# A change to a kernel

A Trainium2 kernel in raw Bass for eight cores. Each change is traced through the code before it is run; then its result is given, and at the end why.

## The inputs

From the reference program:

~~~python
D_MODEL = 1024
BATCH = 16
SEQ = 2048
DEPTH = 1
LRU_WIDTH = D_MODEL
LRU_BLOCKS = 8
LRU_BLOCK_DIM = LRU_WIDTH // LRU_BLOCKS
CONV_WIDTH = 4
LRU_C = 8.0
HG_WIDTH = D_MODEL
HG_EXPAND = 128
HG_HEADS = HG_WIDTH // HG_EXPAND
HG_HEAD_V = HG_WIDTH // HG_HEADS
CHUNK = 64
HG_SCALE = HG_EXPAND ** -0.5
N_BRANCH = 2
EPS = 1e-6
IN_COLS = 2 * LRU_WIDTH + 4 * HG_WIDTH + N_BRANCH * D_MODEL
SPLITS = [LRU_WIDTH, 2 * LRU_WIDTH, 2 * LRU_WIDTH + HG_WIDTH, 2 * LRU_WIDTH + 2 * HG_WIDTH,
          2 * LRU_WIDTH + 3 * HG_WIDTH, 2 * LRU_WIDTH + 4 * HG_WIDTH]
kernel_name = "hybrid_hawk_hgrn2_gated_block"
def setup_inputs(seed: int = 0) -> dict:
    key = jax.random.key(seed)
    ks = jax.random.split(key, 20)
    f32 = jnp.float32
    nrm = lambda k, shape, scale: jax.random.normal(k, shape, f32) * scale
    x = jax.random.normal(ks[0], (BATCH, SEQ, D_MODEL), f32)
    w_in = nrm(ks[1], (DEPTH, D_MODEL, IN_COLS), D_MODEL ** -0.5)
    b_merge = nrm(ks[2], (DEPTH, N_BRANCH * D_MODEL), 0.01)
    conv_w = nrm(ks[3], (DEPTH, CONV_WIDTH, LRU_WIDTH), CONV_WIDTH ** -0.5)
    conv_b = nrm(ks[4], (DEPTH, LRU_WIDTH), 0.01)
    rg_wx = nrm(ks[5], (DEPTH, LRU_BLOCKS, LRU_BLOCK_DIM, LRU_BLOCK_DIM), LRU_BLOCK_DIM ** -0.5)
    rg_bx = nrm(ks[6], (DEPTH, LRU_BLOCKS, LRU_BLOCK_DIM), 0.01)
    rg_wa = nrm(ks[7], (DEPTH, LRU_BLOCKS, LRU_BLOCK_DIM, LRU_BLOCK_DIM), LRU_BLOCK_DIM ** -0.5)
    rg_ba = nrm(ks[8], (DEPTH, LRU_BLOCKS, LRU_BLOCK_DIM), 0.01)
    u = jax.random.uniform(ks[9], (DEPTH, LRU_WIDTH), f32, minval=0.9, maxval=0.999)
    a0 = u ** (1.0 / LRU_C)
    rg_lambda = jnp.log(a0) - jnp.log1p(-a0)
    hg_lb_logits = nrm(ks[10], (DEPTH + 1, HG_WIDTH), 0.1)
    hg_norm_g = 1.0 + nrm(ks[11], (DEPTH, HG_HEAD_V), 0.05)
    proj_a = nrm(ks[12], (DEPTH, LRU_WIDTH, D_MODEL), LRU_WIDTH ** -0.5)
    proj_b = nrm(ks[13], (DEPTH, HG_WIDTH, D_MODEL), HG_WIDTH ** -0.5)
    w_out = nrm(ks[14], (DEPTH, D_MODEL, D_MODEL), D_MODEL ** -0.5)
    norm_g = 1.0 + nrm(ks[15], (DEPTH, D_MODEL), 0.05)
    final_norm_g = 1.0 + nrm(ks[16], (D_MODEL,), 0.05)
    return {"x": x, "w_in": w_in, "b_merge": b_merge, "conv_w": conv_w, "conv_b": conv_b,
            "rg_wx": rg_wx, "rg_bx": rg_bx, "rg_wa": rg_wa, "rg_ba": rg_ba, "rg_lambda": rg_lambda,
            "hg_lb_logits": hg_lb_logits, "hg_norm_g": hg_norm_g, "proj_a": proj_a, "proj_b": proj_b,
            "w_out": w_out, "norm_g": norm_g, "final_norm_g": final_norm_g}
~~~

## The kernel

This version passes the check below. Parts that the changes do not touch are left out, as marked.

~~~python
import numpy as np
import concourse.bass as bass
import concourse.mybir as mybir
from concourse.bass_utils import run_bass_kernel_spmd
F32 = mybir.dt.float32
BF16 = mybir.dt.bfloat16
AF = mybir.ActivationFunctionType
ALU = mybir.AluOpType
D = 1024
SEQ = 2048
NB = 2
TT = 512
NT = SEQ // TT
NTILES = NB * NT
NCH = 8
EPS = 1e-6
LRU_C = 8.0
HG_SCALE = 128.0 ** -0.5
NSLOT = 14
RESIDENT = 8
XLAT = 8000.0
GATES0 = (4, 4, 4, 4)
I1_FIRST = 2
LAST_X = [(NTILES - 1, 2), (NTILES - 1, 3)]
RAWQ = []
RAWF = []
FIRST_GATES = [("gma", 0, e) for e in range(8)] + [("gmb", 0, e) for e in range(8)]
AB = 3000.0
BD0 = 0.43
LOOK = 14
FB = 90000.0
LN_HALF = -0.6931471805599453
P_NG = 0
P_CW = 8
P_CB = 40
P_BX = 48
P_BA = 56
P_LAM = 64
P_L0 = 72
P_L1 = 80
P_HG = 88
P_BM = 89
NPAR = 105
W_IN_COLS = {"xa": 0, "ga": 1024, "q": 2048, "f": 3072, "i": 4096, "gb": 5120, "gma": 6144, "gmb": 7168}
FM = ["xa", "q", "f", "ga", "gb", "gma", "gmb", "pa", "pb"]
TM = ["i", "wo"]
PIECES = [(n, m) for n in FM for m in range(8)] + [(n, e) for n in TM for e in range(8)]
PIDX = {ne: k for k, ne in enumerate(PIECES)}
NP = len(PIECES)
RESIDENT_PIECES = [PIDX["i", e] for e in range(4)] + [PIDX["wo", e] for e in range(RESIDENT - 4)]
PLAN = (3, 3, 0, 4, 2, 4, 3, 1, 4, 2, 3, 4, 3, 4, 2, 3)
STORE = {k: PLAN[n % len(PLAN)] for n, k in enumerate(k for k in range(NP) if k not in RESIDENT_PIECES)}
ENGINES = ("pe", "act", "dve", "pool", "sp")
T_SIG, T_SILU, T_LE = 1, 2, 3
class Buf:
    __slots__ = ("name", "last_w", "readers")
    def __init__(self, name):
        self.name = name
        self.last_w = None
        self.readers = []
class Bank:
    __slots__ = ("name", "last_w", "readers", "users", "left", "phys", "index", "free_at", "pool")
    def __init__(self, pool):
        self.name = "bank"
        self.pool = pool
        self.index = 0
        self.last_w = None
        self.readers = []
        self.users = []
        self.left = 0
        self.phys = None
        self.free_at = 0.0
    @property
    def f32(self):
        return self.phys[:, :]
    @property
    def b16(self):
        return self.phys[:, :].bitcast(BF16)
class Fixed(Buf):
    __slots__ = ("phys",)
    def __init__(self, phys, name):
        Buf.__init__(self, name)
        self.phys = phys
class Op:
    __slots__ = ("eng", "fn", "deps", "order", "succ", "dma_sem", "nbytes", "sig", "need_sig", "cost", "table",
                 "key", "npred", "ready", "end", "seq", "bias", "banks", "chain", "takes", "lat")
    def __init__(self, eng, fn, dma_sem, cost, table, nbytes, bias, seq):
        self.eng = eng
        self.fn = fn
# ... lines 90 to 92 left out
        self.dma_sem = dma_sem
        self.nbytes = nbytes
        self.sig = None
        self.need_sig = False
        self.cost = cost
# ... lines 98 to 108 left out
class Prog:
    HOP = {"pe": 270.0, "act": 220.0, "dve": 180.0, "pool": 150.0, "sp": 100.0}
    OWN = {"pe": 0.0, "act": 200.0, "dve": 180.0, "pool": 150.0, "sp": 0.0}
    DMA_LAT = 2000.0
    DMA_RATE = 308.0
    TABLE = 1300.0
    TABLE_PEN = 9000.0
    TABLE_IDLE = 300.0
    LE_BATCH = 2500.0
    LE_HOLD = 0.0
    def __init__(self, pools):
        self.all = []
        self.pools = pools
        self.ops = {e: [] for e in ENGINES}
        self.chains = {}
    def emit(self, eng, fn, reads=(), writes=(), dma_sem=None, cost=100.0, table=0, nbytes=0, bias=0.0, chain=None, after=(), lat=0.0):
        op = Op(eng, fn, dma_sem, cost, table, nbytes, bias, len(self.all))
        op.lat = lat
        deps = {}
        for b in reads:
            if b.last_w is not None:
                deps[id(b.last_w)] = b.last_w
        for b in writes:
            if b.last_w is not None:
                deps[id(b.last_w)] = b.last_w
            for r in b.readers:
                deps[id(r)] = r
        for d in after:
            deps[id(d)] = d
        for d in deps.values():
            if d.eng == "pe" and eng == "pe":
                op.order.append(d)
            else:
                op.deps.append(d)
                d.need_sig = True
        op.chain = chain
        if chain is not None:
            prev = self.chains.get(chain)
            if prev is not None and id(prev) not in deps:
                op.order.append(prev)
            self.chains[chain] = op
        for b in reads:
            b.readers.append(op)
        for b in writes:
            b.last_w = op
            b.readers = []
        for b in list(reads) + list(writes):
            if isinstance(b, Bank):
                if not b.users:
                    op.takes = b
                b.users.append(op)
                op.banks.append(b)
        if dma_sem is not None:
            op.need_sig = True
        self.all.append(op)
        return op
    def hop(self, a, b):
        if a.dma_sem is not None:
            return 60.0
        if a.eng == b.eng:
            return self.OWN[a.eng]
        return self.HOP[a.eng]
    def arrange(self):
# ... lines 172 to 185 left out
        for p, l in seq.items():
            k = len(self.pools[p])
            for n in range(len(l) - k):
                for u in l[n].users:
                    if u.eng != "pe" and u is not l[n].users[0]:
                        virt[id(u)] = l[n + k].users[0]
        for op in reversed(self.all):
            own = op.cost if op.dma_sem is None else self.DMA_LAT + op.lat + op.nbytes / self.DMA_RATE
            after = 0.0
            for s, lag in op.succ:
# ... lines 196 to 215 left out
        def starts(o):
            if o.takes is not None:
                l = idle[o.takes.pool]
                if not l:
                    return None
                return max(o.ready, min(i[0] for i in l))
            return o.ready
        def pick(e):
# ... lines 224 to 234 left out
            stay = [(v, o) for v, o in c if not o.table or o.table == table]
            move = [(v, o) for v, o in c if o.table and o.table != table]
            if move and table != T_LE and move[0][1].bias < FB:
                first = min(v for v, o in move)
                if sum(o.cost for v, o in move if v <= max(first, now) + 100.0) < self.LE_BATCH:
# ... lines 240 to 247 left out
            if s0 is None:
                return t1, s1
            if t0 <= t1 + self.TABLE_IDLE and not (s1.key < s0.key - self.TABLE_PEN and t1 <= t0):
                return t0, s0
            return t1, s1
        while left:
            best = None
            for e in ENGINES:
                got = pick(e)
                if got is not None and (best is None or got[0] < best[0]):
                    best = (got[0], e, got[1])
            t, e, op = best
# ... lines 260 to 274 left out
            start = t
            if op.table and op.table != table:
                start += self.TABLE
                table = op.table
            free[e] = start + op.cost
            if op.dma_sem is not None:
                took = op.nbytes / self.DMA_RATE
                now = start + op.cost
                dma_free = max(dma_free, now) + took
                if e == "sp":
                    sp_free = max(sp_free, now) + min(2 * took, dma_free - now)
                    op.end = min(sp_free, dma_free) + self.DMA_LAT + op.lat
# ... lines 287 to 304 left out
    def finalize(self, nc, block, engine_sems, out_ops):
# ... lines 306 to 323 left out
        def run(e, engobj):
            waited = {}
            for op in self.ops[e]:
# ... lines 327 to 337 left out
                if op.sig is not None:
                    ins.then_inc(op.sig[0], op.sig[2])
            if e == "sp":
                for sem, val in finals.values():
                    engobj.wait_ge(sem, val)
        @block.tensor
        def _(eng):
            run("pe", eng)
        @block.scalar
        def _(eng):
            run("act", eng)
        @block.vector
        def _(eng):
            run("dve", eng)
        @block.gpsimd
        def _(eng):
            run("pool", eng)
        @block.sync
        def _(eng):
            run("sp", eng)
class Ring:
    def __init__(self, tiles, name):
        self.tiles = tiles
        self.bufs = [Buf("%s%d" % (name, i)) for i in range(len(tiles))]
        self.n = 0
    def take(self):
        i = self.n % len(self.tiles)
        self.n += 1
        return self.tiles[i], self.bufs[i], i
def build_nc():
    nc = bass.Bass("TRN2", target_bir_lowering=False)
    dram = {}
    dram["x"] = nc.dram_tensor("x", [NB * SEQ, D], F32, kind="ExternalInput").ap()
    dram["xt"] = nc.dram_tensor("xt", [NTILES, 128, NCH, TT], F32, kind="ExternalInput").ap()
    dram["wpk"] = nc.dram_tensor("wpk", [NP, 128, 1024], F32, kind="ExternalInput").ap()
    dram["rg_wx"] = nc.dram_tensor("rg_wx", [128, 8, 128], F32, kind="ExternalInput").ap()
    dram["rg_wa"] = nc.dram_tensor("rg_wa", [128, 8, 128], F32, kind="ExternalInput").ap()
    dram["params"] = nc.dram_tensor("params", [128, NPAR], F32, kind="ExternalInput").ap()
    dram["fng"] = nc.dram_tensor("fng", [128, D], F32, kind="ExternalInput").ap()
    dram["consts"] = nc.dram_tensor("consts", [128, 256], F32, kind="ExternalInput").ap()
    dram["y"] = nc.dram_tensor("y", [NB * SEQ, D], F32, kind="ExternalOutput").ap()
    dram["wbf"] = nc.dram_tensor("wbf", [NP, 128, 1024], BF16, kind="Internal").ap()
    _build(nc, dram)
    return nc
def _build(nc, dram):
    from contextlib import ExitStack
    with ExitStack() as es:
        def sb(name, shape, dt):
            return es.enter_context(nc.sbuf_tensor(name, shape, dt))
        def sem(name):
            return es.enter_context(nc.semaphore(name))
        def ring(name, n, shape, dt):
            return Ring([sb("%s%d" % (name, i), shape, dt) for i in range(n)], name)
        PS = [es.enter_context(nc.psum_tensor("PS%d" % i, [128, 512], F32)) for i in range(8)]
        WS = [sb("WS%d" % i, [128, 1024], BF16) for i in range(NSLOT)]
        WR = [sb("WR%d" % i, [128, 1024], BF16) for i in range(RESIDENT)]
        P = Prog({"d": PS[0:4], "b": PS[4:5], "s": PS[5:8], "w": WS})
        engine_sems = {e: sem("s_" + e) for e in ENGINES}
        PAR = sb("PAR", [128, NPAR], F32)
        DP = sb("DP", [128, 88], F32)
        FNG = sb("FNG", [128, D], F32)
        IDB = sb("IDB", [128, 128], BF16)
        IDF = sb("IDF", [128, 128], F32)
        ONF = sb("ONF", [128, 128], F32)
        KEEP = sb("KEEP", [128, TT], BF16)
        NHALF = sb("NHALF", [128, 4], F32)
        EPSC = sb("EPSC", [128, 1], F32)
        MSK = sb("MSK", [128, 128], BF16)
        SMALL = sb("SMALL", [128, 48], F32)
        G3 = sb("G3", [128, 8, 4], F32)
        BREF = sb("BREF", [128, 8, 9], F32)
        HST = sb("HST", [128, 8], F32)
        HALO = sb("HALO", [128, 8, 3], F32)
        TST = sb("TST", [128, 8, 128], F32)
        WX = sb("WXb", [128, 8, 128], BF16)
        WA = sb("WAb", [128, 8, 128], BF16)
        RB = sb("RB", [128, TT], F32)
        HT = [sb("HT%d" % i, [128, NCH, TT], BF16) for i in range(2)]
        SG = sb("SG", [128, 8, TT], BF16)
        GA = sb("GA", [128, 8, TT], BF16)
        GB = sb("GB", [128, 8, TT], BF16)
        SGB = [sb("SGB%d" % i, [128, 8, TT], BF16) for i in range(2)]
        VV = sb("VV", [128, 4, D], BF16)
# ... lines 421 to 439 left out
        r_EP = ring("EP", 3, [128, TT], BF16)
        def bl(name, n):
            return [Buf("%s%d" % (name, i)) for i in range(n)]
        b_PAR, b_DP, b_FNG = Buf("PAR"), Buf("DP"), Buf("FNG")
        b_IDB, b_RB, b_WX, b_WA = Buf("IDB"), Buf("RB"), Buf("WX"), Buf("WA")
        b_EPSC, b_ONF, b_NH, b_IDF, b_MSK, b_KEEP = bl("K", 6)
        b_HT = [bl("HT%d_" % i, NCH) for i in range(2)]
        b_SG, b_GA, b_GB = bl("SG", 8), bl("GA", 8), bl("GB", 8)
        b_SGB = [bl("SGB%d_" % i, 8) for i in range(2)]
        b_VV = [bl("VV%d_" % n, 2) for n in range(4)]
        b_HST, b_HALO = bl("HST", 8), bl("HALO", 8)
        b_TST, b_G3, b_BREF = bl("TST", 8), bl("G3", 8), bl("BREF", 8)
        b_SMX, b_SMF, b_SMH, b_SML = Buf("SMX"), bl("SMF", 4), bl("SMH", 4), [bl("SML%d" % i, 2) for i in range(2)]
        s_c = [sem("ld_c%d" % i) for i in range(5)]
        s_ws = [[sem("ws%d_%d" % (q, i)) for i in range(NSLOT)] for q in range(3)]
        s_wr = [sem("wr%d" % i) for i in range(RESIDENT)]
        s_xf = [sem("xf%d" % i) for i in range(4)]
        s_xr = [sem("ld_x%d" % i) for i in range(4)]
        s_st = [sem("st_y%d" % i) for i in range(4)]
        s_ht = [sem("ld_h%d" % i) for i in range(2)]
        s_xl = [sem("ld_xl%d" % i) for i in range(2)]
        s_last = [sem("st_l%d" % i) for i in range(4)]
        out_ops = []
        par = lambda col: PAR[:, col:col + 1]
        dp = lambda col: DP[:, col:col + 1]
        def act(fn, reads, writes, cost, table=0, bias=0.0):
            return P.emit("act", fn, reads, writes, cost=cost, table=table, bias=bias, chain="tab" if table and bias < FB else None)
        def dve(fn, reads, writes, cost, bias=0.0):
            return P.emit("dve", fn, reads, writes, cost=cost, bias=bias)
        def pool(fn, reads, writes, cost, bias=0.0):
            return P.emit("pool", fn, reads, writes, cost=cost, bias=bias)
        CST = TST[:, 0:2, :].rearrange("p a b -> p (a b)")
        b_cst = b_TST[0:2]
        xv = dram["x"].rearrange("(n j p) d -> n j p d", j=4, p=128)
        yv = dram["y"].rearrange("(n j p) d -> n j p d", j=4, p=128)
        XF = []
        FIRST = []
        def rsqrt_small(c0, w, n, bs, bias=0.0):
            pool(lambda e: e.tensor_scalar(SMALL[:, c0:c0 + w], SMALL[:, c0:c0 + w], 1.0 / n, EPS, ALU.mult, ALU.add), [bs], [bs], 300.0, bias=bias)
            pool(lambda e: e.tensor_tensor(SMALL[:, c0:c0 + w], SMALL[:, c0:c0 + w], NHALF[:, 0:w], ALU.pow), [bs, b_NH], [bs], 160.0 + 220.0 * w, bias=bias)
            return SMALL[:, c0:c0 + w]
        def x_load(tile, j, after=()):
            T, b, i = r_XR.take()
            P.emit("sp", lambda e: e.dma_start(out=T[:, :], in_=xv[tile, j]), writes=[b], dma_sem=s_xr[i], cost=450.0, nbytes=1 << 19, after=after, lat=XLAT if tile < 4 else 2000.0)
            return T, b, i
        def ht_load(tile):
            p = tile % 2
            after = [P.chains["dense"]] if "dense" in P.chains else ()
            P.emit("pool", lambda e: e.dma_start(out=HT[p][:, :, :], in_=dram["xt"][tile]), writes=b_HT[p], dma_sem=s_ht[p],
                   cost=560.0, nbytes=1 << 21, after=after)
        def ht_first():
            F = [GA[:, :, :].rearrange("p c t -> p (c t)").bitcast(F32), GB[:, :, :].rearrange("p c t -> p (c t)").bitcast(F32)]
            T4 = []
            for g in range(4):
                T, b = F[g // 2][:, (g % 2) * D:(g % 2 + 1) * D], (b_GA, b_GB)[g // 2][4 * (g % 2):4 * (g % 2) + 4]
                T4.append((T, b))
                XF.append(P.emit("sp", lambda e, g=g, T=T: e.dma_start(out=T.rearrange("p (c t) -> p c t", c=2), in_=dram["xt"][0, :, 2 * g:2 * g + 2, :]),
                                 writes=b, dma_sem=s_xf[g], cost=450.0, nbytes=1 << 19, bias=FB))
            ps = Bank("b")
            def ones(S, bS, g):
                P.emit("pe", lambda e: e.matmul(ps.f32, ONF[:, :], S[:, :], start=(g == 0), stop=(g == 4)), [bS, b_ONF], [ps],
                       cost=1100.0, bias=FB, chain="rb")
            for g in range(4):
# ... lines 503 to 514 left out
            for c in range(NCH):
                T, b = T4[c // 2]
                act(lambda e, c=c, T=T: e.activation(HT[1][:, c, :], T[:, (c % 2) * TT:(c % 2 + 1) * TT], AF.Copy, scale=par(P_NG + c)), b + [b_PAR], [b_HT[1][c]], 590.0)
            for c in range(NCH):
                T, b = T4[c // 2]
                dve(lambda e, c=c, T=T: e.scalar_tensor_tensor(HT[0][:, c, :], T[:, (c % 2) * TT:(c % 2 + 1) * TT], par(P_NG + c), RB[:, :], ALU.mult, ALU.mult),
                    b + [b_RB, b_PAR], [b_HT[0][c]], 670.0)
        def ht_make(tile):
            after = [P.chains["dense"]] if tile == 1 else ()
# ... lines 524 to 529 left out
            for j in range(4):
                G, bg, _ = r_DG.take()
                dve(lambda e, G=G, j=j: e.tensor_scalar(G[:, :], IDF[:, :], rs[:, j:j + 1], None, ALU.mult), [b_IDF, b_SMX], [bg], 210.0)
                P.emit("pe", lambda e, G=G, j=j: e.matmul(pt.f32[:, j * 128:(j + 1) * 128], ONF[:, :], G[:, :], start=True, stop=True),
                       [bg, b_ONF], [pt], cost=230.0, chain="rb")
            act(lambda e: e.activation(RB[:, :], pt.f32, AF.Copy), [pt], [b_RB], 490.0)
            H, bH = HT[tile % 2], b_HT[tile % 2]
            for c in range(NCH):
                dve(lambda e, c=c: e.scalar_tensor_tensor(H[:, c, :], H[:, c, :], par(P_NG + c), RB[:, :], ALU.mult, ALU.mult),
                    [bH[c], b_RB, b_PAR], [bH[c]], 670.0)
        b_WBF = bl("WBF", NP)
        nload = {}
        groups = []
        kept = {}
        def load_piece(name, e_, tile):
# ... lines 545 to 549 left out
            if k in RESIDENT_PIECES:
                i = len(kept)
                W = Fixed(WR[i], "WR%d" % i)
                kept[k] = W
                P.emit("pool", lambda e: e.dma_start(out=W.phys[:, :], in_=dram["wpk"][k]), [], [W], dma_sem=s_wr[i], cost=560.0, nbytes=1 << 19,
                       after=hold, chain="load")
                return W
            W = Bank("w")
            st = STORE[k]
            if tile > st:
                P.emit("sp", lambda e: e.dma_start(out=W.phys[:, :], in_=dram["wbf"][k]), [b_WBF[k]], [W], dma_sem=s_ws[0], cost=450.0, nbytes=290000, chain="load")
            else:
                P.emit("pool", lambda e: e.dma_start(out=W.phys[:, :], in_=dram["wpk"][k]), [], [W], dma_sem=s_ws[1], cost=560.0, nbytes=1 << 19,
                       after=hold, chain="load")
                if tile == st:
                    P.emit("sp", lambda e: e.dma_start(out=dram["wbf"][k], in_=W.phys[:, :]), [W], [b_WBF[k]], dma_sem=s_ws[2], cost=450.0, nbytes=290000)
            return W
        def group_fm(name, m, tile, src, src_bufs):
            W = load_piece(name, m, tile)
            ps = Bank("d")
            for k in range(8):
                P.emit("pe", lambda e, k=k: e.matmul(ps.f32, W.phys[:, k * 128:(k + 1) * 128], src(k), start=(k == 0), stop=(k == 7)),
                       [W] + src_bufs(k), [ps], cost=217.0, chain="dense")
            groups.append(P.chains["dense"])
            return ps
        def group_tm(W, src, src_bufs):
            ps = Bank("d")
            for k in range(8):
                P.emit("pe", lambda e, V=W[k // 2], k=k: e.matmul(ps.f32, src(k), V.phys[:, (k % 2) * 512:(k % 2 + 1) * 512], start=(k == 0), stop=(k == 7)),
                       [W[k // 2]] + src_bufs(k), [ps], cost=217.0, chain="dense")
            groups.append(P.chains["dense"])
            return ps
        def hsrc(tile):
            p = tile % 2
            return (lambda k: HT[p][:, k, :]), (lambda k: [b_HT[p][k]])
        live = {}
        def xa_group(tile, m):
            it = tile % NT
            raw = tile == 0 and m < 2
            ps = group_fm("xa", m, tile, *hsrc(1 if raw else tile))
            X, bX, _ = r_XA.take()
            C, bC, _ = r_XC.take()
            if it == 0:
                pool(lambda e: e.memset(X[:, 0:3], 0.0), [], [bX], 180.0)
            else:
                pool(lambda e: e.tensor_copy(X[:, 0:3], HALO[:, m, :]), [b_HALO[m]], [bX], 500.0)
            if raw:
                dve(lambda e: e.tensor_tensor(X[:, 3:3 + TT], ps.f32, RB[:, :], ALU.mult), [ps, b_RB], [bX], 690.0)
            else:
                act(lambda e: e.activation(X[:, 3:3 + TT], ps.f32, AF.Copy), [ps], [bX], 490.0)
            if it < NT - 1:
                pool(lambda e: e.tensor_copy(HALO[:, m, :], X[:, TT:TT + 3]), [bX], [b_HALO[m]], 500.0)
            dve(lambda e: e.tensor_scalar(C[:, :], X[:, 0:TT], par(P_CW + m), par(P_CB + m), ALU.mult, ALU.add), [bX, b_PAR], [bC], 440.0)
            for k in range(1, 4):
                dve(lambda e, k=k: e.scalar_tensor_tensor(C[:, :], X[:, k:k + TT], par(P_CW + 8 * k + m), C[:, :], ALU.mult, ALU.add),
                    [bX, bC, b_PAR], [bC], 690.0)
            live["xc", tile, m] = (C, bC)
        def bd_unit(tile, m):
            X, bX = live["xc", tile, m]
            C, bC, _ = r_XCB.take()
            dve(lambda e: e.tensor_copy(C[:, :], X[:, :]), [bX], [bC], 335.0)
            I, bI, _ = r_GI.take()
            A, bA, _ = r_AA.take()
            ps = Bank("b")
            P.emit("pe", lambda e, ps=ps: e.matmul(ps.f32, WX[:, m, :], C[:, :], start=True, stop=True), [b_WX, bC], [ps], cost=217.0, chain="rb")
            act(lambda e, ps=ps: e.activation(I[:, :], ps.f32, AF.Tanh, bias=dp(72 + m), scale=0.5), [ps, b_DP], [bI], 590.0, T_SILU)
            ps = Bank("b")
            P.emit("pe", lambda e, ps=ps: e.matmul(ps.f32, WA[:, m, :], C[:, :], start=True, stop=True), [b_WA, bC], [ps], cost=217.0, chain="rb")
            act(lambda e, ps=ps: e.activation(A[:, :], ps.f32, AF.Tanh, bias=dp(80 + m), scale=0.5), [ps, b_DP], [bA], 590.0, T_SILU)
            dve(lambda e: e.scalar_tensor_tensor(X[:, :], I[:, :], 1.0, X[:, :], ALU.add, ALU.mult), [bX, bI], [bX], 615.0)
            live["aa", tile, m] = (A, bA)
        def lru_unit(tile, m):
            it = tile % NT
            X, bX = live.pop(("xc", tile, m))
            A, bA = live.pop(("aa", tile, m))
            M, bM, _ = r_MM.take()
# ... lines 626 to 628 left out
            act(lambda e: e.activation(M[:, :], M[:, :], AF.Exp, scale=0.5, bias=LN_HALF), [bM], [bM], 530.0, T_LE)
            dve(lambda e: e.tensor_tensor(X[:, :], X[:, :], M[:, :], ALU.mult), [bX, bM], [bX], 615.0)
            if it == 0:
                dve(lambda e: e.tensor_tensor_scan(M[:, :], A[:, :], X[:, :], 0.0, ALU.mult, ALU.add), [bA, bX], [bM], 1200.0)
            else:
                dve(lambda e: e.tensor_tensor_scan(M[:, :], A[:, :], X[:, :], HST[:, m:m + 1], ALU.mult, ALU.add), [bA, bX, b_HST[m]], [bM], 1200.0)
            if it < NT - 1:
                pool(lambda e: e.tensor_copy(HST[:, m:m + 1], M[:, TT - 1:TT]), [bM], [b_HST[m]], 500.0)
            live["mm", tile, m] = (M, bM)
        def ya_unit(tile, m):
            M, bM = live.pop(("mm", tile, m))
            dve(lambda e: e.tensor_tensor(SG[:, m, :], M[:, :], SG[:, m, :], ALU.mult), [bM, b_SG[m]], [b_SG[m]], 615.0)
        def q_group(tile, m):
            ps = group_fm("q", m, tile, *hsrc(tile))
            Q, bQ, _ = r_QT.take()
            if (tile, m) in RAWQ:
                B, bB, _ = live["bb", tile, m] = r_BB.take()
                dve(lambda e: e.tensor_copy(B[:, :], ps.f32), [ps], [bB], 615.0)
                act(lambda e: e.activation(Q[:, :], B[:, :], AF.Silu), [bB], [bQ], 490.0, T_SILU)
            else:
                act(lambda e: e.activation(Q[:, :], ps.f32, AF.Silu), [ps], [bQ], 490.0, T_SILU)
            live["q", tile, m] = (Q, bQ)
        def f_group(tile, m):
            ps = group_fm("f", m, tile, *hsrc(tile))
            S, bS, _ = r_SS.take()
            if (tile, m) in RAWF:
                dve(lambda e: e.tensor_copy(S[:, :], ps.f32), [ps], [bS], 615.0)
                act(lambda e: e.activation(S[:, :], S[:, :], AF.Tanh, scale=-0.5), [bS], [bS], 490.0, T_SILU)
            else:
                act(lambda e: e.activation(S[:, :], ps.f32, AF.Tanh, scale=-0.5), [ps], [bS], 490.0, T_SILU)
            live["s", tile, m] = (S, bS)
        def decay_unit(tile, m):
            S, bS = live["s", tile, m]
            B, bB, _ = live.pop(("bb", tile, m), None) or r_BB.take()
            act(lambda e: e.activation(B[:, :], S[:, :], AF.Ln, bias=dp(8 + m), scale=dp(40 + m)), [bS, b_DP], [bB], 700.0, T_LE)
            dve(lambda e: e.tensor_tensor_scan(B[:, :], KEEP[:, :], B[:, :], 0.0, ALU.mult, ALU.add), [bB, b_KEEP], [bB], 1130.0)
            dve(lambda e: e.tensor_copy(BREF[:, m, 1:9], B[:, 63::64]), [bB], [b_BREF[m]], 100.0)
            B4 = B[:, :].rearrange("p (n t) -> p n t", n=4)
            dve(lambda e: e.tensor_tensor(B4[:, :, 0:64], B4[:, :, 0:64], BREF[:, m, 1:9:2].unsqueeze(2).to_broadcast([128, 4, 64]), ALU.subtract),
                [bB, b_BREF[m]], [bB], 350.0)
            dve(lambda e: e.tensor_tensor(G3[:, m, :], BREF[:, m, 0:8:2], BREF[:, m, 1:9:2], ALU.add), [b_BREF[m]], [b_G3[m]], 100.0)
            pool(lambda e: e.tensor_copy(BREF[:, m, 0:1], BREF[:, m, 8:9]), [b_BREF[m]], [b_BREF[m]], 500.0)
            live["b", tile, m] = (B, bB)
# ... lines 672 to 684 left out
        def i_load(tile, h):
            live["wi", tile, h] = [load_piece("i", h * 4 + g, tile) for g in range(4)]
        def i_group(tile, h, j):
            p = tile % 2
            if j == 0:
                i_load(tile, h)
            ps = group_tm(live["wi", tile, h], lambda k: HT[p][:, k, j * 128:(j + 1) * 128], lambda k: [b_HT[p][k]])
            dve(lambda e: e.tensor_copy(VV[:, j, h * 512:(h + 1) * 512], ps.f32), [ps], [b_VV[j][h]], 615.0)
        def ga_group(tile, m):
            ps = group_fm("ga", m, tile, *hsrc(tile))
            act(lambda e: e.activation(SG[:, m, :], ps.f32, AF.Silu), [ps], [b_SG[m]], 490.0, T_SILU)
        def gb_group(tile, m):
            ps = group_fm("gb", m, tile, *hsrc(tile))
            z = tile % 2
            act(lambda e: e.activation(SGB[z][:, m, :], ps.f32, AF.Silu), [ps], [b_SGB[z][m]], 490.0, T_SILU)
        def gm_group(name, tile, m):
            ps = group_fm(name, m, tile, *hsrc(tile))
            G, bG, c = (GA, b_GA, 56) if name == "gma" else (GB, b_GB, 64)
            act(lambda e: e.activation(G[:, m, :], ps.f32, AF.Tanh, bias=dp(c + m), scale=0.5), [ps, b_DP], [bG[m]], 590.0, T_SILU)
        def ape(fn, reads, writes):
            P.emit("pe", fn, reads, writes, cost=56.0, bias=AB, chain="attn")
        CS = [slice(n * 128, (n + 1) * 128) for n in range(4)]
        def att_a(tile, m):
# ... lines 708 to 710 left out
            L, bL, _ = r_KTT.take()
            T, bT, _ = r_ATT.take()
            for n in range(4):
                ape(lambda e, n=n: e.transpose(p1.b16[:, CS[n]], K[:, CS[n]], IDB[:, :]), [bK, b_IDB], [p1])
            act(lambda e: e.activation(L[:, :, :].rearrange("p h d -> p (h d)"), p1.b16[:, 0:512], AF.Copy), [p1], [bL], 490.0, bias=AB)
            for n in range(4):
                ape(lambda e, n=n: e.matmul(pa.f32[:, CS[n]], K[:, CS[n]], Q[:, CS[n]], start=True, stop=True), [bK, bQ], [pa])
            dve(lambda e: e.tensor_tensor(T[:, :, :], pa.f32.rearrange("p (h t) -> p h t", h=4),
                                          MSK[:, :].unsqueeze(1).to_broadcast([128, 4, 128]), ALU.mult), [pa, b_MSK], [bT], 615.0, bias=AB)
            live["a", tile, m] = (L, bL, T, bT)
        def att_b(tile, m):
            it = tile % NT
            L, bL, T, bT = live.pop(("a", tile, m))
            Q, bQ = live.pop(("q", tile, m))
            live.pop(("k", tile, m))
            po, pk = Bank("s"), Bank("s")
            S, bS, _ = r_ST.take()
            SB, bSB, _ = r_SBF.take()
            h = m // 4
            vcol = slice(m * 128, (m + 1) * 128)
            last = it == NT - 1
            n_kv = 3 if last else 4
            for n in range(n_kv):
                ape(lambda e, n=n: e.matmul(pk.f32[:, CS[n]], L[:, n, :], VV[:, n, vcol], start=True, stop=True), [bL, b_VV[n][h]], [pk])
            inter = [n for n in range(4) if not (it == 0 and n == 0)]
            cur, bcur = TST[:, m, :], b_TST[m]
            for n in range(4):
                if n in inter:
                    act(lambda e, n=n, cur=cur: e.activation(SB[:, n, :], cur, AF.Copy, scale=G3[:, m, n:n + 1]), [bcur, b_G3[m]], [bSB], 292.0, bias=AB)
                if n < n_kv:
                    dst, bdst = (S[:, n, :], bS) if n < 3 else (TST[:, m, :], b_TST[m])
                    if n in inter:
                        dve(lambda e, n=n, cur=cur, dst=dst: e.scalar_tensor_tensor(dst, cur, G3[:, m, n:n + 1], pk.f32[:, CS[n]], ALU.mult, ALU.add),
                            [pk, bcur, b_G3[m]], [bdst], 290.0, bias=AB)
                    else:
                        dve(lambda e, n=n, dst=dst: e.tensor_copy(dst, pk.f32[:, CS[n]]), [pk], [bdst], 200.0, bias=AB)
                    cur, bcur = dst, bdst
            for n in range(4):
                ape(lambda e, n=n: e.matmul(po.f32[:, CS[n]], T[:, n, :], VV[:, n, vcol], start=True, stop=n not in inter), [bT, b_VV[n][h]], [po])
                if n in inter:
                    ape(lambda e, n=n: e.matmul(po.f32[:, CS[n]], Q[:, CS[n]], SB[:, n, :], start=False, stop=True), [bQ, bSB], [po])
            c0 = 16 + 4 * (m % 4)
            bs = b_SMH[m % 4]
            J, bJ, _ = r_JNK.take()
            act(lambda e: e.activation(J[:, :], po.f32, AF.Square), [po], [bJ], 520.0, bias=AB)
            dve(lambda e: e.tensor_reduce(SMALL[:, c0:c0 + 4], J[:, :].rearrange("p (h v) -> p h v", h=4), mybir.AxisListType.X, ALU.add), [bJ], [bs], 600.0, bias=AB)
            rs = rsqrt_small(c0, 4, 128, bs, AB)
            O, bO, _ = r_ONB.take()
            dve(lambda e: e.tensor_tensor(O[:, :, :], po.f32.rearrange("p (h v) -> p h v", h=4), rs.unsqueeze(2).to_broadcast([128, 4, 128]), ALU.mult),
                [po, bs], [bO], 615.0, bias=AB)
            live["o", tile, m] = (O, bO)
        def att_c(tile, m):
            O, bO = live.pop(("o", tile, m))
            z = tile % 2
            p2 = Bank("s")
            for n in range(4):
                ape(lambda e, n=n: e.transpose(p2.b16[:, CS[n]], O[:, n, :], IDB[:, :]), [bO, b_IDB], [p2])
            dve(lambda e: e.scalar_tensor_tensor(SGB[z][:, m, :], p2.b16[:, 0:512], par(P_HG), SGB[z][:, m, :], ALU.mult, ALU.mult),
                [p2, b_PAR, b_SGB[z][m]], [b_SGB[z][m]], 670.0, bias=AB)
        def pa_group(tile, m):
            ps = group_fm("pa", m, tile, lambda k: SG[:, k, :], lambda k: [b_SG[k]])
            dve(lambda e: e.scalar_tensor_tensor(GA[:, m, :], GA[:, m, :], 1.0, ps.f32, ALU.add, ALU.mult), [ps, b_GA[m]], [b_GA[m]], 615.0)
        def pb_group(tile, m):
            z = tile % 2
            ps = group_fm("pb", m, tile, lambda k: SGB[z][:, k, :], lambda k: [b_SGB[z][k]])
            dve(lambda e: e.scalar_tensor_tensor(GB[:, m, :], GB[:, m, :], 1.0, ps.f32, ALU.add, ALU.mult), [ps, b_GB[m]], [b_GB[m]], 615.0)
            dve(lambda e: e.tensor_tensor(GB[:, m, :], GB[:, m, :], GA[:, m, :], ALU.add), [b_GB[m], b_GA[m]], [b_GB[m]], 335.0)
        def wo_load(tile, h):
            live["wo", tile, h] = [load_piece("wo", h * 4 + g, tile) for g in range(4)]
        def wo_group(tile, j, h):
            if j == 0:
                wo_load(tile, h)
            if h == 0:
                live["x", tile, j] = x_load(tile, j) if (tile, j) not in LAST_X else x_last(tile, j)
            X, bX, i = live["x", tile, j]
            sl = slice(h * 512, h * 512 + 512)
            ps = group_tm(live["wo", tile, h], lambda k: GB[:, k, j * 128:(j + 1) * 128], lambda k: [b_GB[k]])
            dve(lambda e: e.scalar_tensor_tensor(X[:, sl], ps.f32, 0.5, X[:, sl], ALU.mult, ALU.add), [ps, bX], [bX], 615.0)
            if tile == NTILES - 1 and j > 1:
                c0 = 40 + 2 * (j - 2) + h
                bm = b_SML[j - 2]
                Q, bq, _ = r_JNK.take()
                act(lambda e: e.activation(Q[:, :], X[:, sl], AF.Square, scale=D ** -0.5, accum_out=SMALL[:, c0:c0 + 1]), [bX], [bq, bm[h]], 530.0)
                if h == 0:
                    pool(lambda e: e.tensor_scalar(SMALL[:, c0:c0 + 1], SMALL[:, c0:c0 + 1], EPS, None, ALU.add), [bm[0]], [bm[0]], 300.0)
                bY = live["y", j, h] = Buf("Y%d" % h)
                dve(lambda e: e.tensor_tensor(X[:, sl], X[:, sl], FNG[:, sl], ALU.mult), [bX, b_FNG], [bX, bY], 615.0)
                if h == 1:
                    r, r0 = SMALL[:, c0:c0 + 1], SMALL[:, c0 - 1:c0]
                    pool(lambda e: e.tensor_scalar(r, r, r0, None, ALU.add), bm, bm[1:], 300.0)
                    pool(lambda e: e.tensor_tensor(r, r, NHALF[:, 0:1], ALU.pow), bm[1:] + [b_NH], bm[1:], 280.0)
                    for g in range(2):
                        sg, bg = slice(512 * g, 512 * g + 512), live["y", j, g]
                        if j == 3 and g == 0:
                            dve(lambda e, sg=sg: e.tensor_scalar(X[:, sg], X[:, sg], r, None, ALU.mult), [bg, bm[1]], [bg], 455.0)
                        else:
                            act(lambda e, sg=sg: e.activation(X[:, sg], X[:, sg], AF.Copy, scale=r), [bg, bm[1]], [bg], 500.0)
                        out_ops.append(P.emit("sp", lambda e, sg=sg: e.dma_start(out=yv[tile, j, :, sg], in_=X[:, sg]), [bg], [], dma_sem=s_last[2 * (j - 2) + g], cost=450.0, nbytes=1 << 18))
            elif h == 1:
                Q, bq, _ = r_SQJ.take()
                act(lambda e: e.activation(Q[:, :], X[:, :], AF.Square, accum_out=SMALL[:, 40 + j:41 + j]), [bX], [bq, b_SMF[j]], 1240.0)
                rs = rsqrt_small(40 + j, 1, D, b_SMF[j])
                dve(lambda e: e.scalar_tensor_tensor(X[:, :], X[:, :], rs, FNG[:, :], ALU.mult, ALU.mult), [bX, b_SMF[j], b_FNG], [bX], 1200.0)
                out_ops.append(P.emit("sp", lambda e: e.dma_start(out=yv[tile, j], in_=X[:, :]), [bX], [], dma_sem=s_st[i], cost=450.0, nbytes=1 << 19))
        def x_last(tile, j):
            p = (tile + 1) % 2
            g = LAST_X.index((tile, j))
            T = HT[p][:, 4 * g:4 * g + 4, :].rearrange("p c t -> p (c t)").bitcast(F32)
            b = Buf("XL%d" % g)
            P.emit("sp", lambda e: e.dma_start(out=T, in_=xv[tile, j]), writes=b_HT[p][4 * g:4 * g + 4] + [b], dma_sem=s_xl[g], cost=450.0, nbytes=1 << 19)
            return T, b, 0
        def setup():
            P.emit("sp", lambda e: e.dma_start(out=PAR[:, :], in_=dram["params"]), writes=[b_PAR], dma_sem=s_c[0], cost=450.0, nbytes=60000, bias=99000.0)
            dve(lambda e: e.memset(EPSC[:, :], EPS), [], [b_EPSC], 60.0, FB)
            act(lambda e: e.activation(SMALL[:, 47:48], EPSC[:, :], AF.Exp), [b_EPSC], [Buf("warm")], 200.0, T_LE, FB)
            d = [b_DP]
            dv = lambda fn, r: P.emit("dve", fn, r + d, d, cost=170.0, bias=FB)
            al = lambda fn, r: P.emit("act", fn, r + d, d, cost=210.0, table=T_LE, bias=FB)
            al(lambda e: e.activation(DP[:, 32:40], PAR[:, P_LAM:P_LAM + 8], AF.Exp, scale=-1.0), [b_PAR])
            al(lambda e: e.activation(DP[:, 40:48], DP[:, 32:40], AF.Ln, bias=1.0), [])
            dv(lambda e: e.tensor_tensor(DP[:, 16:24], PAR[:, P_L1:P_L1 + 8], PAR[:, P_L0:P_L0 + 8], ALU.subtract), [b_PAR])
            al(lambda e: e.activation(DP[:, 16:24], DP[:, 16:24], AF.Exp), [])
            dv(lambda e: e.tensor_scalar(DP[:, 16:24], DP[:, 16:24], 1.0, None, ALU.add), [])
            dv(lambda e: e.reciprocal(DP[:, 8:16], DP[:, 16:24]), [])
            dv(lambda e: e.tensor_scalar(DP[:, 16:24], DP[:, 8:16], -0.5, 0.5, ALU.mult, ALU.add), [])
            al(lambda e: e.activation(DP[:, 24:32], DP[:, 16:24], AF.Ln, scale=HG_SCALE), [])
            dve(lambda e: e.memset(ONF[:, :], 1.0), [], [b_ONF], 100.0)
            dve(lambda e: e.memset(NHALF[:, :], -0.5), [], [b_NH], 100.0)
        def setup_late():
            d = [b_DP]
            dv = lambda fn, r: P.emit("dve", fn, r + d, d, cost=170.0, after=FIRST)
            dv(lambda e: e.tensor_tensor(DP[:, 8:16], DP[:, 8:16], DP[:, 16:24], ALU.add), [])
            dv(lambda e: e.tensor_scalar(DP[:, 0:8], DP[:, 40:48], -LRU_C, None, ALU.mult), [])
            dv(lambda e: e.tensor_scalar(DP[:, 48:56], DP[:, 40:48], -0.5 * LRU_C, None, ALU.mult), [])
            dv(lambda e: e.tensor_scalar(DP[:, 40:48], DP[:, 16:24], -1.0, None, ALU.mult), [])
            dv(lambda e: e.tensor_scalar(DP[:, 56:72], PAR[:, P_BM:P_BM + 16], 0.5, None, ALU.mult), [b_PAR])
            dv(lambda e: e.tensor_scalar(DP[:, 72:88], PAR[:, P_BX:P_BX + 16], 0.5, None, ALU.mult), [b_PAR])
        def setup_consts():
            hold = [P.chains["dense"]]
            P.emit("sp", lambda e: e.dma_start(out=CST, in_=dram["consts"]), writes=b_cst, dma_sem=s_c[2], cost=450.0, nbytes=130000, after=hold, lat=6000.0)
            P.emit("pool", lambda e: e.dma_start(out=WX[:, :, :], in_=dram["rg_wx"]), writes=[b_WX], dma_sem=s_c[3], cost=560.0, nbytes=1 << 19, chain="load")
            P.emit("pool", lambda e: e.dma_start(out=WA[:, :, :], in_=dram["rg_wa"]), writes=[b_WA], dma_sem=s_c[4], cost=560.0, nbytes=1 << 19, chain="load")
            dve(lambda e: e.tensor_copy(IDB[:, :], CST[:, 0:128]), b_cst, [b_IDB], 230.0)
            dve(lambda e: e.tensor_copy(IDF[:, :], CST[:, 0:128]), b_cst, [b_IDF], 230.0)
            dve(lambda e: e.tensor_copy(MSK[:, :], CST[:, 128:256]), b_cst, [b_MSK], 230.0)
            pool(lambda e: e.memset(KEEP[:, :], 1.0), [], [b_KEEP], 600.0)
            pool(lambda e: e.memset(KEEP[:, 0::64], 0.0), [], [b_KEEP], 100.0)
            pool(lambda e: e.memset(BREF[:, :, 0:1], 0.0), [], b_BREF, 100.0)
        AB = 20000.0
        setup()
        ev = []
        def at(time, fn, *args):
            ev.append((time, len(ev), fn, args))
        def pair(c):
            return [(c // 4, 2 * (c % 4) + e) for e in range(2)] if 0 <= c < 4 * NTILES else []
        at(-3.5, ht_first)
        at(-0.31, setup_late)
        at(0.17, setup_consts)
        at(1.2, lambda: P.emit("sp", lambda e: e.dma_start(out=FNG[:, :], in_=dram["fng"]), writes=[b_FNG], dma_sem=s_c[1], cost=450.0, nbytes=1 << 19,
                                after=[P.chains["dense"]]))
        for t in range(1, NTILES):
            at(4 * t - 2.4, ht_load, t)
            at(4 * t - 2.2, ht_make, t)
        for c in range(-1, 4 * NTILES + 4):
            t, ph = c // 4, c % 4
            cur, prev, nxt = pair(c), pair(c - 1), pair(c + 1)
            S, N = [], []
            for a in cur:
                S += [(q_group,) + a, (f_group,) + a]
            final = 4 * NTILES - 1
            gated = prev if c < final else prev + cur if c == final else []
            S += [(ga_group,) + a for a in gated]
            S += [(gb_group,) + a for a in gated]
            name, tt = ("gmb", t - 1) if ph < 2 else ("gma", t)
            if t == 0 and c >= 0:
                S += [(gm_group,) + g for g in FIRST_GATES[sum(GATES0[:c]):sum(GATES0[:c + 1])]]
            elif c in (4, 5):
                S += [(gm_group,) + g for g in FIRST_GATES[sum(GATES0):][(c - 4) * 4:(c - 3) * 4]]
            elif 0 <= tt < NTILES - 1 and (name, tt) != ("gmb", 0) or tt == NTILES - 1 and name == "gma":
                S += [(gm_group, name, tt, 4 * (ph % 2) + e) for e in range(4)]
            elif tt == NTILES - 1 and ph == 0:
                S += [(gm_group, name, tt, e) for e in range(8)]
            N += [(xa_group,) + a for a in nxt]
            before, here, after = 0 <= t - 1, 0 <= t < NTILES, t + 1 < NTILES
            if ph == 0 and before:
                N += [(pa_group, t - 1, e) for e in range(8)]
            if ph == 1 and here:
                N += [(i_group, t, 1, e) for e in range(4 if t else I1_FIRST)]
            if c == 2:
                N += [(i_group, 0, 1, e) for e in range(I1_FIRST, 4)]
            if ph == 1 and before:
                N += [(pb_group, t - 1, e) for e in range(4)]
            early = 0 if t == NTILES - 1 else 4
            if ph == 2 and before:
                N += [(pb_group, t - 1, e) for e in range(4, 8)] + [(wo_group, t - 1, e // 2, e % 2) for e in range(early)]
            if ph == 3 and before:
                N = [(wo_group, t - 1, e // 2, e % 2) for e in range(early, 8)] + N
            if ph == 3 and here and after or c == 0:
                N += [(i_group, t + (ph == 3), 0, e) for e in range(4)]
            for n, g in enumerate(S):
# ... lines 911 to 928 left out
def _consts():
    c = np.zeros((128, 256), np.float32)
    c[:, 0:128] = np.eye(128, dtype=np.float32)
    s = np.arange(128)[:, None]
    t = np.arange(128)[None, :]
    c[:, 128:256] = (s <= t).astype(np.float32)
    return c
def _pack_params(inp):
    def fm(v, n):
        return np.ascontiguousarray(np.asarray(v, np.float32).reshape(n, 128).T)
# ... lines 939 to 951 left out
def _pack_weights(inp):
# ... lines 953 to 956 left out
    for n, (name, e) in enumerate(PIECES):
        W = extra[name] if name in extra else w_in[:, W_IN_COLS[name]:W_IN_COLS[name] + 1024]
# ... lines 959 to 964 left out
def make_in_maps(inp, n_cores=8):
# ... lines 966 to 975 left out
    for c in range(n_cores):
        m = dict(shared)
        xc = x[NB * c:NB * (c + 1)].reshape(NB * SEQ, D)
        m["x"] = np.ascontiguousarray(xc)
        m["xt"] = np.ascontiguousarray(xc.reshape(NTILES, TT, NCH, 128).transpose(0, 3, 2, 1))
        maps.append(m)
    return maps
def kernel(**inputs):
    nc = build_nc()
    in_maps = make_in_maps(inputs)
    res = run_bass_kernel_spmd(nc, in_maps, core_ids=list(range(8)))
    out = np.concatenate([np.asarray(r["y"]).reshape(NB, SEQ, D) for r in res.results], axis=0)
    return out.astype(np.float32)
~~~

## The check

Each version is built for the chip and then run in the instruction-level simulator with its race detector on. The run must end, and the outputs must be finite and agree with the reference within bounds. A version can fail by a data race, a semaphore race, a deadlock, NaN or inf, wrong values, a read of memory that it has not written, or a refusal by the build. The simulator fills memory that was never written with NaN and refuses most reads of bytes that still belong to an earlier tile. The race detector takes semaphore waits and drains, with what follows from them, as order. Queue order serves between TensorE's matmuls and transposes, except in the row-tile case below; on another engine it does not order a compute instruction's write after an earlier compute instruction's read, whatever the distance. It also counts as data races, when nothing orders them, two engines on one PSUM bank and 32-partition quadrant, reads included; two matmuls from different row tiles of one tiling mode into one bank and quadrant; and two Pool instructions in which different Q7 cores both read or both write the same 16 partitions, the cores being counted from each operand's start partition. A wait on an engine's compute instruction covers its earlier compute instructions. Most reads of SBUF or PSUM bytes last written under another tensor's name are refused, padding included.

## Change 1, to the kernel above

~~~diff
--- before.py
+++ after.py
@@ -783,24 +783,24 @@
             if h == 0:
                 live["x", tile, j] = x_load(tile, j) if (tile, j) not in LAST_X else x_last(tile, j)
             X, bX, i = live["x", tile, j]
+            bX = bX[h] if (tile, j) in LAST_X else bX
             sl = slice(h * 512, h * 512 + 512)
             ps = group_tm(live["wo", tile, h], lambda k: GB[:, k, j * 128:(j + 1) * 128], lambda k: [b_GB[k]])
             dve(lambda e: e.scalar_tensor_tensor(X[:, sl], ps.f32, 0.5, X[:, sl], ALU.mult, ALU.add), [ps, bX], [bX], 615.0)
-            if tile == NTILES - 1 and j > 1:
+            if (tile, j) in LAST_X:
                 c0 = 40 + 2 * (j - 2) + h
                 bm = b_SML[j - 2]
                 Q, bq, _ = r_JNK.take()
                 act(lambda e: e.activation(Q[:, :], X[:, sl], AF.Square, scale=D ** -0.5, accum_out=SMALL[:, c0:c0 + 1]), [bX], [bq, bm[h]], 530.0)
                 if h == 0:
                     pool(lambda e: e.tensor_scalar(SMALL[:, c0:c0 + 1], SMALL[:, c0:c0 + 1], EPS, None, ALU.add), [bm[0]], [bm[0]], 300.0)
-                bY = live["y", j, h] = Buf("Y%d" % h)
-                dve(lambda e: e.tensor_tensor(X[:, sl], X[:, sl], FNG[:, sl], ALU.mult), [bX, b_FNG], [bX, bY], 615.0)
+                dve(lambda e: e.tensor_tensor(X[:, sl], X[:, sl], FNG[:, sl], ALU.mult), [bX, b_FNG], [bX], 615.0)
                 if h == 1:
                     r, r0 = SMALL[:, c0:c0 + 1], SMALL[:, c0 - 1:c0]
                     pool(lambda e: e.tensor_scalar(r, r, r0, None, ALU.add), bm, bm[1:], 300.0)
                     pool(lambda e: e.tensor_tensor(r, r, NHALF[:, 0:1], ALU.pow), bm[1:] + [b_NH], bm[1:], 280.0)
                     for g in range(2):
-                        sg, bg = slice(512 * g, 512 * g + 512), live["y", j, g]
+                        sg, bg = slice(512 * g, 512 * g + 512), live["x", tile, j][1][g]
                         if j == 3 and g == 0:
                             dve(lambda e, sg=sg: e.tensor_scalar(X[:, sg], X[:, sg], r, None, ALU.mult), [bg, bm[1]], [bg], 455.0)
                         else:
@@ -816,8 +816,8 @@
             p = (tile + 1) % 2
             g = LAST_X.index((tile, j))
             T = HT[p][:, 4 * g:4 * g + 4, :].rearrange("p c t -> p (c t)").bitcast(F32)
-            b = Buf("XL%d" % g)
-            P.emit("sp", lambda e: e.dma_start(out=T, in_=xv[tile, j]), writes=b_HT[p][4 * g:4 * g + 4] + [b], dma_sem=s_xl[g], cost=450.0, nbytes=1 << 19)
+            b = bl("XL%d_" % g, 2)
+            P.emit("sp", lambda e: e.dma_start(out=T, in_=xv[tile, j]), writes=b_HT[p][4 * g:4 * g + 4] + b, dma_sem=s_xl[g], cost=450.0, nbytes=1 << 19)
             return T, b, 0
         def setup():
             P.emit("sp", lambda e: e.dma_start(out=PAR[:, :], in_=dram["params"]), writes=[b_PAR], dma_sem=s_c[0], cost=450.0, nbytes=60000, bias=99000.0)
~~~

### Trace

1. Hunks.
 - `wo_group`, top: `bX = bX[h] if (tile, j) in LAST_X else bX`. One record per half for (7,2) and (7,3).
 - The condition becomes `(tile, j) in LAST_X`.
 - `bY` goes; the FNG multiply writes only `bX`.
 - `bg` becomes `live["x", tile, j][1][g]`.
 - `x_last`: `b = bl("XL%d_" % g, 2)`, both records written by the load.

 Semaphores, shapes and addresses stay.

2. Is the condition the same set? NTILES = 2*4 = 8, so LAST_X = [(7,2),(7,3)], and the old test was tile 7 with j above 1. Equal. `bl` is defined in `_build` ahead of use, and `b_HT[p][4 * g:4 * g + 4] + b` joins two lists. No lambda captures `bX`.

3. Do bytes reach each half before use? The DMA is `last_w` of both records, so half 0 and half 1 each wait on `s_xl[g]` through `[ps, bX]`. It writes all 1024 fp32 columns of T under the HT[0] name, p = 8 % 2 = 0. Old readers of HT[0] are still covered by the `b_HT` writes.

4. Does the final scale follow the FNG multiply? For half 0, j = 2: stt writes XL0_0, Square reads it, FNG writes it after that reader, the final scale reads and writes it, and the store reads it. For half 1 the chain is the same on XL0_1. Columns 0-511 and 512-1023 are disjoint, so X itself is ordered. The stores keep `s_last[0..3]`.

5. What did the single record also order? Formerly the half-1 stt wrote the same `bX` as the half-0 FNG multiply, so it waited for half 0's Square and FNG. That edge is gone: half 1's stt now needs only its bank and the DMA. Which storage did the edge protect besides X?

6. SMALL columns at tile 7. For j = 0, 1: `accum_out=SMALL[:, 40 + j:41 + j]` under `b_SMF[j]`, columns 40 and 41. For j = 2: `c0 = 40 + 2 * (j - 2) + h`, columns 40 and 41 again, under `b_SML[0][h]`. For j = 3: 42 and 43. So column 41 belongs both to (7,1) and to (7,2) half 1, under different records, and `emit` draws no edge between them.

7. Which order then keeps (7,1)'s last read of column 41, the DVE `X * rs * FNG`, before the ACT Square of (7,2) half 1? Only that Square's wait on its DVE stt, which covers earlier DVE instructions. It serves if the (7,1) final op sits ahead of that stt in the DVE list. Half 0 on column 40 has the same form, against the (7,0) final op.

8. Times by the emitted costs, zero at the end of (7,1) h=1 matmuls, groups 8*217 = 1736 ns apart, other work ignored.
 - (7,0) final op: h=1 stt starts at -3.20 us, Square 1.24, pool 0.30 and 0.38, with hops; DVE starts it near 0.04 and ends near 1.24.
 - (7,1) h=1 stt is ready at 0.27, starts near 1.24, ends 1.85. Square 2.03 to 3.27, pool until about 4.32; its final op is ready near 4.47.
 - (7,2) h=0 stt at 2.01 to 2.62, after the (7,0) final op: column 40 holds. Square 3.27 to 3.80; FNG ready 4.02, ends 4.64.
 - (7,2) h=1 stt: bank ready at 2*1.736 + 0.27 = 3.74, now with no other wait, so it starts at 3.74 and ends 4.36. Its Square is ready near 4.54.

9. Formerly that stt waited for FNG, ready about 4.64 + 0.18 = 4.82, behind the (7,1) final op ready at 4.47. Now it lands ahead of it in the DVE list. The ACT Square then writes column 41 with nothing ordering it against the DVE read of `rs`. The two engines are unsynchronized without a semaphore, as the Trainium skill's architecture page states.

10. Could something else close it? `r_JNK` is separate from `r_SQJ`; `bm[1]` has no earlier user; the (7,1) records are `b_SMF[1]` and its own X. None joins the two. Parts of `arrange` and `pick` are left out, so the exact order is an estimate, though the lost edge is certain.

11. Remaining: the pool `r + r0` reads both `bm` records, and column 40's EPS add precedes it through `bm[0]`. Sound.

12. Weighing: X ordering by halves holds; the shared column 41 has lost the dependency that kept its users apart, and the estimated order puts the overwriting Square unordered with the (7,1) final read. Forecast: a data race on SMALL, with wrong values as its possible by-product; a pass remains if the scheduler places the (7,1) op first.

Verdict before the run: it fails with a data race (chance of passing: 21 in 100).

### Result

The version failed with a data race.

~~~text
RaceCondition: Single-core race (core 0)
WRITE(SMALL) without proper synchronization with prior op READ(SMALL) which is DVE instruction #1922, but this WRITE is only synchronized with DVE instructions through #1920.
Prior Instruction I-15755 : DVE TensorScalarPtr out=[dt.float32@XR0_set:[[1024, 128], [1, 1024]]] in=[dt.float32@XR0_set:[[1024, 128], [1, 1024]], dt.float32@SMALL_set+41:[[48, 128], [1, 1]], dt.float32@FNG_set:[[1024, 128], [1, 1024]]] op0=AluOpType.mult reverse0=False op1=AluOpType.mult reverse1=False apply_transpose=False is_tensor_scalar_addr=False is_scalar_tensor_tensor=True is_tensor_tensor_scan=False negate_second_output=False  update:S[s_dve]++1
Current Instruction I-12059 : ACT Activation out=[dt.float32@JNK0_set:[[512, 128], [1, 512]], dt.float32@SMALL_set+41:[[48, 128], [1, 1]]] in=[dt.float32@HT0_set+512:[[2048, 128], [1, 512]], 0, 0.03125, 0] func=ActivationFunctionType.Square  update:S[s_act]++1
~~~

## Trying a fix

Step 9 found this: DVE #1922 (I-15755, XR0) is (7,1)'s final read of SMALL+41; I-12059 is (7,2)'s half-1 Square, synchronized only through #1920. `b_SMF[c0 - 40]` in its writes supplies the edge and covers columns 40, 42 and 43 too, keeping the halves of X independent.

~~~diff
--- before.py
+++ after.py
@@ -792,5 +792,5 @@
                 bm = b_SML[j - 2]
                 Q, bq, _ = r_JNK.take()
-                act(lambda e: e.activation(Q[:, :], X[:, sl], AF.Square, scale=D ** -0.5, accum_out=SMALL[:, c0:c0 + 1]), [bX], [bq, bm[h]], 530.0)
+                act(lambda e: e.activation(Q[:, :], X[:, sl], AF.Square, scale=D ** -0.5, accum_out=SMALL[:, c0:c0 + 1]), [bX], [bq, bm[h], b_SMF[c0 - 40]], 530.0)
                 if h == 0:
                     pool(lambda e: e.tensor_scalar(SMALL[:, c0:c0 + 1], SMALL[:, c0:c0 + 1], EPS, None, ALU.add), [bm[0]], [bm[0]], 300.0)
~~~

Indices 0 to 3 match columns 40 to 43, so each Square waits for the last DVE reader of its column. Every such reader is emitted earlier, so no cycle arises, and no storage or semaphore is added. The new edges can shift the computed order and expose another unrecorded overlap, but X, JNK and the sums stay covered by records. A pass is likely. Chance of passing: 91 in 100.

The patched version passed the check.

The pass confirms that the recorded reader closes the reported race; it does not prove the edges on the other columns one by one, and the patched version was not run on a chip. It cures the fault: each last-row Square now waits for the reader of its column. The halves of X keep their own records; what is given up is that (7,2) half 1's Square may run ahead of (7,1)'s final multiply. The message does not print "(7,1)": that row follows from column 41 and the emission order, and is likely rather than named.

## Why change 1 failed

`emit` draws edges from records, not from addresses, and a write must be synchronized with the earlier read of the same bytes. Before the change, half 1's first DVE operation waited for half 0's FNG multiply, which likely kept it behind row (7,1)'s final multiply in the DVE list. On a chip (not run), unsynced access is a real hazard by the Trainium skill's architecture page, and an early write would corrupt row (7,1)'s scale.

The trace in hindsight. Steps 6, 7 and 9 decided it. Step 8's times recount, but its FNG end at 4.64 fits only the old order: with half 1's first operation on the DVE from 3.74 to 4.36, the FNG multiply could start at 4.36 and end near 4.97. Step 7's "Only that Square's wait on its DVE stt" holds for this read: the Square also writes `bq`, a JNK tile of the ring that `att_b` uses, but the DVE reduces there precede the `pb` groups that the last rows need, so a wait on one could not cover the reader. Step 8 was an estimate that ignored other work and rested on left-out parts of `arrange` and `pick`. The result settles step 10's doubt: the reader sits two DVE instructions past what the Square waits for. The failing run reported nothing on columns 42 and 43, which settles nothing for them; in the patched version they have recorded edges as well.

To carry over. When one dependency record is split into finer ones, list every other storage, such as shared statistic columns, whose users were ordered only through the old record and the resulting schedule.
